# A change to a kernel

A Trainium2 kernel in raw Bass. Each change is traced through the code before it is run; then its result is given, and at the end why.

## The inputs

From the reference program:

~~~python
D_MODEL = 1024
BATCH = 1
SEQ = 2048
DEPTH = 1
DEC_BATCH = 8
DEC_SEQ = 4
PAST_LEN = 16384
PAGE_SIZE = 128
S5_WIDTH = D_MODEL // 2
S5_GROUP = 16
S5_GROUPS = S5_WIDTH // S5_GROUP
S5_STATE = 64
GLA_HEADS = 4
GLA_KEY_WIDTH = D_MODEL // 4
GLA_VAL_WIDTH = D_MODEL // 2
GLA_DK = GLA_KEY_WIDTH // GLA_HEADS
GLA_DV = GLA_VAL_WIDTH // GLA_HEADS
GLA_GATE_RANK = 16
GLA_TAU = 16.0
GLA_CHUNK = 64
D_FF = 4 * D_MODEL
EPS = 1e-6
OFF_U = 0
OFF_Q = OFF_U + S5_WIDTH
OFF_K = OFF_Q + GLA_KEY_WIDTH
OFF_V = OFF_K + GLA_KEY_WIDTH
OFF_R = OFF_V + GLA_VAL_WIDTH
OFF_A = OFF_R + GLA_VAL_WIDTH
OFF_GS = OFF_A + GLA_GATE_RANK
OFF_GG = OFF_GS + D_MODEL
IN_WIDTH = OFF_GG + D_MODEL
kernel_name = "s5_gla_gated_hybrid_step"
_drawn_inputs = setup_inputs
def setup_inputs(seed: int = 0) -> dict:
    key = jax.random.key(seed)
    ks = jax.random.split(key, 32)
    f32 = jnp.float32
    nrm = lambda i, shape, scale: jax.random.normal(ks[i], shape, f32) * scale
    n_idx = jnp.arange(S5_STATE, dtype=f32)[None, :]
    return {
        "x_prompt": nrm(0, (BATCH, SEQ, D_MODEL), 1.0),
        "x_sample": nrm(1, (DEC_BATCH, DEC_SEQ, D_MODEL), 1.0),
        "state_s5_re": nrm(2, (DEC_BATCH, S5_GROUPS, S5_STATE), 1.0),
        "state_s5_im": nrm(3, (DEC_BATCH, S5_GROUPS, S5_STATE), 1.0),
        "state_gla": nrm(4, (DEC_BATCH, GLA_HEADS, GLA_DK, GLA_DV), 0.5),
        "g_mix": 1.0 + nrm(5, (D_MODEL,), 0.02),
        "w_in": nrm(6, (D_MODEL, IN_WIDTH), D_MODEL ** -0.5),
        "lam_re": -0.5 + nrm(7, (S5_GROUPS, S5_STATE), 0.01),
        "lam_im": jnp.pi * n_idx + nrm(8, (S5_GROUPS, S5_STATE), 0.01),
        "log_dt": jax.random.uniform(ks[9], (S5_GROUPS,), f32, math.log(1e-3), math.log(1e-1)),
        "b_re": nrm(10, (S5_GROUPS, S5_STATE, S5_GROUP), (2.0 * S5_GROUP) ** -0.5),
        "b_im": nrm(11, (S5_GROUPS, S5_STATE, S5_GROUP), (2.0 * S5_GROUP) ** -0.5),
        "c_re": nrm(12, (S5_GROUPS, S5_GROUP, S5_STATE), (2.0 * S5_STATE) ** -0.5),
        "c_im": nrm(13, (S5_GROUPS, S5_GROUP, S5_STATE), (2.0 * S5_STATE) ** -0.5),
        "d_skip": nrm(14, (S5_GROUPS, S5_GROUP), 1.0),
        "w_s5_glu": nrm(15, (S5_WIDTH, S5_WIDTH), S5_WIDTH ** -0.5),
        "w_gate_up": nrm(16, (GLA_GATE_RANK, GLA_KEY_WIDTH), GLA_GATE_RANK ** -0.5),
        "b_gate": nrm(17, (GLA_KEY_WIDTH,), 0.01),
        "g_gla_norm": 1.0 + nrm(18, (GLA_DV,), 0.02),
        "w_s5_br": nrm(19, (S5_WIDTH, D_MODEL), S5_WIDTH ** -0.5),
        "w_gla_br": nrm(20, (GLA_VAL_WIDTH, D_MODEL), GLA_VAL_WIDTH ** -0.5),
        "w_out": nrm(21, (D_MODEL, D_MODEL), D_MODEL ** -0.5),
        "g_ffn": 1.0 + nrm(22, (D_MODEL,), 0.02),
        "w_ff1": nrm(23, (D_MODEL, D_FF), D_MODEL ** -0.5),
        "w_ff2": nrm(24, (D_FF, D_MODEL), D_FF ** -0.5),
        "g_final": 1.0 + nrm(25, (D_MODEL,), 0.02),
    }
def setup_inputs(seed=0):
    import zlib
    import numpy as np
    out = dict(_drawn_inputs(seed))
    spreads = {}
    factors = {'lam_re': 4.161, 'b_gate': 8.0, 'g_gla_norm': 8.0, 'g_ffn': 3.249, 'g_final': 2.777}
    for name, (base, spread) in spreads.items():
        noise = np.random.default_rng([zlib.crc32(name.encode()), seed]).standard_normal(out[name].shape)
        drawn = base * np.exp(spread * noise) if base else spread * noise
        out[name] = jnp.asarray(drawn.astype(out[name].dtype))
    for name, factor in factors.items():
        out[name] = (out[name] * factor).astype(out[name].dtype)
    return out
~~~

## The kernel

This version passes the check below. Parts that the changes do not touch are left out, as marked.

~~~python
from contextlib import ExitStack
import concourse.bass as bass
import numpy as np
from concourse import mybir
F32 = mybir.dt.float32
F32R = mybir.dt.float32r
U8 = mybir.dt.uint8
ALU = mybir.AluOpType
ACT = mybir.ActivationFunctionType
P = 128
D_MODEL = 1024
SEQ = 2048
DEC_BATCH, DEC_SEQ = 8, 4
S5_WIDTH, S5_GROUP, S5_GROUPS, S5_STATE = 512, 16, 32, 64
HEADS, DK, DV = 4, 64, 128
# ... lines 16 to 21 left out
TP = SEQ // HALVES
DS = DEC_BATCH // HALVES
DT = DS * DEC_SEQ
N = TP + DT
QS = DEC_BATCH
QT = QS * DEC_SEQ
# ... lines 28 to 30 left out
NB = [len(blocks) for blocks in BLK]
# ... lines 32 to 37 left out
J = 8
PAIRS = S5_GROUPS // 2
# ... lines 40 to 48 left out
C = 128
CHUNKS = TP // C
STEPS = [CHUNKS, CHUNKS + 1]
LEVELS = [64, 32, 16, 8, 4, 2, 1]
# ... lines 53 to 60 stand in the diff
IT_R = IT_M1 + 6
IT_M2 = IT_R + 2
# ... lines 63 to 66 left out
D_JOBS = ([("bg", m) for m in range(4)] + [("glu", m) for m in range(4)] + [("bg", 4), ("bg", 5)]
          + [("bs", 0), ("bg", 6), ("bs", 1), ("bg", 7)] + [("bs", m) for m in range(2, 8)])
# ... lines 69 to 73 left out
GATES_BACK = {2: ("gg", 2), 3: ("gs", 0), 4: ("gg", 4), 5: ("gs", 2), 6: ("gg", 6), 7: ("gs", 4), 8: ("gs", 6)}
# ... lines 75 to 81 left out
    at, step, n = JOB_AT[job[0]]
# ... lines 83 to 106 left out
    assert sum(sum(each) for each in B_EACH[_half]) == 2 * NB[_half] * len(B_JOBS)
    assert sum(C_EACH[_half]) == 2 * NB[_half] * len(C_JOBS)
PARTS = [2 * HEADS, 2 * HEADS + 1]
# ... lines 110 to 115 stand in the diff
A_E, E_W = A_G + 2 * W, 1096
A_END = A_E + E_W
Z_W = 130
# ... lines 119 to 121 left out
X_HI = [A_H, A_Z]
X_LO = [A_H1, A_O]
QKV = [A_Z, A_H1]
WORK = [A_M, A_H]
SIDE = [A_O, A_M]
S_WA, S_WH = 0, 1024
S_LOW, S_GT = 3072, [3072 + W, 0]
S_UP = [5184, 5184 + J * UC[1]]
# ... lines 130 to 137 stand in the diff
S_SMALL = 7488
W_R = S5_GROUPS * UC[1]
Q_V = 4 * W
C_SLOT = [C_W * r for r in range(CR)]
E_VTS = A_E
E_ST = [A_E + HEADS * DV + 2 * YC[1] * x for x in range(2)]
# ... lines 144 to 163 left out
SP_X, SP_OG, SP_Z5, SP_O5, SP_MG, SP_H2, SP_ALL = 0, 8, 12, 16, 20, 28, 36
# ... lines 165 to 178 left out
class Arena:
# ... lines 180 to 186 left out
    def __getitem__(self, key):
        rows, span = key
# ... lines 189 to 193 left out
def build(nc, xT, wpack, wa, wgu_d, vec_d, ident_d, masks_d, dmask_d, s5small, b_d, c_d, cbd_d, dcol_d,
# ... lines 195 to 200 left out
    with ExitStack() as ctx:
# ... lines 202 to 205 left out
        fa, ra = regions("f", F32), regions("r", F32R)
# ... lines 207 to 213 left out
        khT = sb("khT", [P, 256])
# ... lines 215 to 222 left out
        decay = sb("decay", [P, 2, 2 * QS])
# ... lines 224 to 233 left out
        ps = ctx.enter_context(nc.psum_tensor("ps", [P, 8, 512], F32))
# ... lines 235 to 243 left out
        x_landed = [sem(f"x_landed{k}") for k in range(KT_D)]
# ... lines 245 to 250 left out
        full_ready, hi_ready, split_ready = sem("full_ready"), sem("hi_ready"), sem("split_ready")
        u_pad, u_landed = sem("u_pad"), sem("u_landed")
        u_stored = [sem("u_stored0"), sem("u_stored1")]
# ... lines 254 to 268 left out
        vt_done, vt_ready, kht_done, kht_ready = sem("vt_done"), sem("vt_ready"), sem("kht_done"), sem("kht_ready")
        level_a_done, level_done, att_ready = sem("level_a_done"), sem("level_done"), sem("att_ready")
        o_done, o_read, sup_done, s_ready = sem("o_done"), sem("o_read"), sem("sup_done"), sem("s_ready")
# ... lines 272 to 284 left out
        def ft(half, at, k=0):
            return tile(fa, half, at, k)
        def rt(half, at, k=0):
            return tile(ra, half, at, k)
        def hf(half, at, k=0):
            return tile(ra, half, at, k).bitcast(F32)
        def fv(at, n):
            return fa[:, at:at + n]
# ... lines 293 to 319 left out
        def qk_chunk(half, first, c, L):
            at = QKV[half] + first * W
            return fa[:, at:at + 2 * W].rearrange("p (t n) -> p t n", t=2)[:, :, c * C:c * C + L]
        def v_chunk(half, c):
# ... lines 324 to 329 stand in the diff
            return 3 + b if n == NORM[0]["y"] else 6 + b % 2
        consts = [(ident[:, :], ident_d), (dcol[:, :], dcol_d)]
        mask_floats = [(fv(A_M, NL * 256 + 512), masks_d)]
        block = ctx.enter_context(nc.Block())
        @block.sync
        def _(sp):
            def gla_gate_back(half, m):
                sp.wait_ge(gg_stored[m % 2], (half * 4 + m // 2 + 1) * 16)
                sp.dma_start(ft(half, X_LO[half], m), gg_dram[m, :, 0:NT[half]]).then_inc(gg_landed[m], 16)
            def s5_gate_back(half, m):
                sp.wait_ge(gs_stored[m % 2], (half * 4 + m // 2 + 1) * 16)
                sp.dma_start(ft(half, X_HI[half], m), gs_dram[m, :, 0:NT[half]]).then_inc(gs_landed[m], 16)
            def first_gate_back(half):
                sp.wait_ge(gg_stored[0], (half * 4 + 1) * 16)
                sp.wait_ge(mul_ready, half * CHUNKS + STEPS[half])
                sp.dma_start(ft(half, A_G, 1), gg_dram[0, :, 0:NT[half]]).then_inc(gg_landed[0], 16)
            def branch_loads(half, n):
                if n == FIRST_GATE:
                    first_gate_back(half)
                elif n == 0:
                    sp.wait_ge(*job_used(half, ("gg", KT_D - 1)))
                    gla_gate_back(half, 1)
                elif n == 1:
                    m, yc = KT_S - 1, YC[half]
                    sp.wait_ge(yrow_read, (half + 1) * TWOS)
                    rows = fv(SIDE[half] + S_Y + m * S_YM[half], J * yc)
                    for j in range(J):
                        sp.dma_start(y_dram[half][m].rearrange("(g h) j c -> j h g c", h=S5_GROUP)[j],
                                     rows[j * 16:(j + 1) * 16, :].rearrange("p (g c) -> p g c", c=yc)).then_inc(yrow3_stored, 16)
                    sp.wait_ge(yrow3_stored, (half + 1) * 16 * J)
                    sp.dma_start(fv(SIDE[half] + S_Y + m * S_YM[half], J * yc), y_dram[half][m].rearrange("p j c -> p (j c)")
                                 ).then_inc(yperm_landed[m], 16)
                elif n in GATES_BACK:
                    kind, m = GATES_BACK[n]
                    for x in (m, m + 1):
                        if kind == "gg":
                            gla_gate_back(half, x)
# ... lines 367 to 372 stand in the diff
                for at in (0, RANK_LO):
                    sp.dma_start(wgu[at:at + RANK, :], wgu_d).then_inc(wgu_landed, 16)
                for dst, src in mask_floats:
                    sp.dma_start(dst, src).then_inc(masks_landed, 16)
                sp.dma_start(fv(SIDE[0] + S_WA, KT_D * P), wa).then_inc(wa_landed, 16)
                sp.dma_start(fv(B_C, 512), b_d).then_inc(bc_landed, 16)
                sp.dma_start(fv(B_C + 512, 512), c_d).then_inc(bc_landed, 16)
                sp.dma_start(fv(B_CBD, 1024), cbd_d).then_inc(cbd_landed, 16)
            for half in range(HALVES):
                for i in range(IT_FF * RING):
                    branch_loads(half, i - JOB_FIRST[JOB["bg", 0]] - RING)
                    k = i - JOB_FIRST[JOB["u", 1]] - RING - RAW
                    if half and 0 <= k < KT_D:
                        sp.wait_ge(y_ready, k + 1)
                        sp.dma_start(yT[0, :, k * N:k * N + TP], ft(0, X_HI[0], k)).then_inc(y_stored, 16)
# ... lines 388 to 390 left out
                    if g >= RAW:
                        sp.wait_ge(w_split[(g - RAW) % RING], (g - RAW) // RING + 1)
                    sp.dma_start(w_raw[:, g % RAW, :], wpack[LOADS[i]]).then_inc(w_landed[g % RAW], 16)
                with sp.Fori(IT_FF, ITERS) as it:
                    for s in range(RING):
                        sp.wait_ge(w_split[(s - RAW) % RING], half * ITERS + it + (1 if s >= RAW else 0))
# ... lines 397 to 399 left out
            for b, (c0, cn) in enumerate(BLK[half]):
                for k in range(0, KT_D, RING):
                    sp.wait_ge(y_ready, KT_D + 2 * b + k // RING + 1)
                    y = fv(X_HI[half] + k * W, RING * W).rearrange("p (k n) -> p k n", n=W)
                    own = min(cn, N - c0)
                    out = [yT[h, :, k * N:(k + RING) * N].rearrange("p (k n) -> p k n", n=N) for h in range(HALVES)]
                    sp.dma_start(out[half][:, :, c0:c0 + own], y[:, :, c0:c0 + own]).then_inc(y_stored, 16)
                    if own < cn:
                        sp.dma_start(out[0][:, :, TP:N], y[:, :, N:W]).then_inc(y_stored, 16)
# ... lines 409 to 427 left out
        def _(pe):
# ... lines 429 to 434 left out
            def tiles_of(half, s, k, total, wh, wl, hi, lo):
                for b, (c0, cn) in enumerate(BLK[half]):
                    ins = three(ps[:, 3 * s + b, 0:cn], wh, wl, hi(k)[:, c0:c0 + cn], lo(k)[:, c0:c0 + cn],
                                k == 0, k == total - 1)
                return ins
            def product(half, s, blocks, hi, lo):
                for n, (place, it) in enumerate(blocks):
                    pe.wait_ge(w_split[place], it + 1)
                    for q in range(4):
# ... lines 444 to 450 stand in the diff
                out = ps[:, block_bank(half, job, b), 0:cn]
                n = NB[half] * j + b
                if x == 0:
                    pe.wait_ge(dense_read[n % 2], BANK_BASE[half] + n // 2)
                place, use = (first + x) % RING, half * ITERS + (first + x) // RING + 1
                if b == 0:
# ... lines 457 to 462 stand in the diff
                    last.then_inc(w_used[place], 1)
                elif first + x == end - 1:
                    last.then_inc(dense_done, 1)
            def dense_block(half, job, b, hi, lo):
                for x in range(JOB_FIRST[JOB[job] + 1] - JOB_FIRST[JOB[job]]):
                    dense(half, job, b, x, hi, lo)
            def dense_tile(half, job, hi, lo):
                for b in range(NB[half]):
                    dense_block(half, job, b, hi, lo)
# ... lines 472 to 482 left out
            def first_pair(half, stage, it, split, hi, lo, between=None):
                for s in range(2):
                    set_free(half, s, stage, 0)
                for n in range(2):
                    for s in range(2):
                        pe.wait_ge(w_split[2 * s + n], it + 1)
                    for q in range(4):
                        k = 4 * n + q
                        if half == 0 and split == SP_X and k == 0:
                            for b, (c0, cn) in enumerate(BLK[0]):
                                pe.wait_ge(split_ready if b else first_split, 1)
# ... lines 494 to 497 left out
                        pe.wait_ge(split_ready, half * SP_ALL + split + k + 1)
# ... lines 499 to 533 left out
            def values(half, m):
                pe.wait_ge(*block_read(half, ("v", m), NB[half] - 1))
                if m >= 2:
                    pe.wait_ge(vt_ready, half * HEADS + m - 1)
# ... lines 538 to 542 left out
                for c in range(CHUNKS):
                    last = pe.transpose(ps[:, bank + c // 4, c % 4 * DV:(c % 4 + 1) * DV], fv(stage + c * C, C), ident[:, :])
                if half:
                    last = pe.transpose(ps[0:QT, bank + 2, 0:DV], fv(stage + TP, QT), ident[:, :])
                last.then_inc(vt_done, 1)
            def gla_keys(half, c):
                L = QT if c == CHUNKS else C
                n = half * CHUNKS + c
                if c == 0:
                    pe.wait_ge(vt_ready, (half + 1) * HEADS)
# ... lines 553 to 559 stand in the diff
                dec = c == CHUNKS
# ... lines 561 to 579 stand in the diff
            def gla_states(half, c):
                pe.wait_ge(s_ready, half * CHUNKS + c + 1)
                for h in range(HEADS):
                    rows, t = rows_of(h)
                    qq = SIDE[half] + S_DE[c % 2] + DE_Q + t * C
                    last = pe.matmul(ps[:, 2 + h, 384:512], fa[rows, qq:qq + C], gla_s[rows, c % 2, t, :],
                                     start=True, stop=False)
                last.then_inc(level_done, 1)
            def gla_own(half, c):
                n, vt = half * CHUNKS + c, v_chunk(half, c)
                pe.wait_ge(att_ready, n + 1)
                pe.wait_ge(s_ready, n + 2)
                for h in range(HEADS):
                    slot = SIDE[half] + S_ATT + (2 * (h % 2) + h // 2) * C
                    last = pe.matmul(ps[:, 2 + h, 384:512], fv(slot, C), fv(vt + h * DV, DV), start=False, stop=True)
                last.then_inc(o_done, 1)
            def gla_sums(half, c):
                n = half * CHUNKS + c
                pe.wait_ge(kht_ready, n + 1)
                vt = v_chunk(half, c)
# ... lines 600 to 606 stand in the diff
                pe.wait_ge(ktm_ready, 1)
                for s in range(QS):
                    for h in range(HEADS):
                        rows, t = rows_of(h)
                        kk, at = SIDE[half] + S_KTM[s // 4] + s % 4 * 256 + h * DK, (s * 2 + t) * DV
                        last = pe.matmul(ps[rows, at // 512, at % 512:at % 512 + DV], fa[0:QT, kk:kk + DK],
                                         fa[0:QT, E_VTS + h * DV:E_VTS + (h + 1) * DV], start=True, stop=True)
                last.then_inc(sup_done, 1)
            def gla_dec_outs(half):
                L, vt = QT, v_chunk(half, CHUNKS)
                pe.wait_ge(att_ready, half * CHUNKS + CHUNKS + 1)
# ... lines 618 to 622 left out
                for t in range(2):
                    for s in range(QS):
                        for h in (2 * t, 2 * t + 1):
                            rows, _ = rows_of(h)
# ... lines 627 to 646 left out
            def s5_rows(half, x):
# ... lines 648 to 655 left out
                def rows(g):
# ... lines 657 to 667 left out
            def output_columns(half, n):
                pe.wait_ge(onorm_ready, half + 1)
                pe.wait_ge(yrow_read, half * TWOS + min(n // 2, HEADS - 1) + 2)
# ... lines 671 to 674 left out
                else:
                    h, part = n // 2, n % 2
# ... lines 677 to 701 left out
            def ff_last(half):
                g, hb = FF_GROUPS - 1, X_LO[half]
                hi, lo = (lambda k: rt(half, hb, k)), (lambda k: rt(half, hb, 4 + k))
# ... lines 705 to 740 left out
            def low_rank(half):
                set_free(half, 0, "gate", 0)
                pe.wait_ge(wa_split, half + 1)
                for k in range(KT_D):
                    at = SIDE[half] + S_WH + k * RANK_W
                    both, high = ra[:, at:at + RANK_W], ra[:, at:at + RANK]
                    hi, lo = rt(half, X_HI[half], k), rt(half, X_LO[half], k)
# ... lines 748 to 757 left out
            for half in range(HALVES):
# ... lines 759 to 827 left out
                for x in range(TWOS):
# ... lines 829 to 831 left out
                    for t in (2 * x, 2 * x + 1):
                        for part in c_parts(half, t):
                            dense(half, *part, x_hi, x_lo)
                        if t == 2 * x:
                            for n in PART_SETS[half][x]:
# ... lines 837 to 845 stand in the diff
                            pe.wait_ge(split_ready, half * SP_ALL + (SP_Z5 if kind == "glu" else SP_O5) + KT_S)
                        dense_tile(half, (kind, m), z_hi, z_lo)
# ... lines 848 to 872 left out
        def _(act):
# ... lines 874 to 901 left out
            def high_parts(half, first, count, src, dst, start=0):
                for k in range(start, count):
                    act.wait_ge(full_ready, full_count(half, first + k + 1))
                    act.activation(rt(half, dst, k), ft(half, src, k), ACT.Copy).then_inc(hi_ready, 1)
            def input_load(half):
                for k in range(0, KT_D, X_PIECE):
                    dst = fv(X_LO[half] + k * W, X_PIECE * W).rearrange("p (k n) -> p k n", n=W)
                    def src(h):
                        return xT[h, :, k * N:(k + X_PIECE) * N].rearrange("p (k n) -> p k n", n=N)
                    act.dma_start(dst[:, :, 0:N], src(half)).then_inc(x_landed[k], 16)
                    act.dma_start(dst[:, :, N:W], src(0)[:, :, TP:N]).then_inc(x_landed[k], 16)
            def first_input():
                for k in range(KT_D):
                    act.dma_start(ft(0, X_LO[0], k), xT[0, :, k * N:k * N + TP]).then_inc(x_landed[k], 16)
# ... lines 916 to 920 left out
            def input_norm(half):
                for k in range(KT_D):
                    if half == 0:
                        act.wait_ge(x_landed[k], 16)
                    elif k % X_PIECE == 0:
                        act.wait_ge(x_landed[k], 32 + (16 if half else 0))
# ... lines 927 to 934 left out
            def u_tile(half, m):
# ... lines 936 to 938 left out
                if m >= 2:
                    act.wait_ge(u_stored[m % 2], (half * 2 + m // 2) * 16)
                for b, (c0, cn) in enumerate(BLK[half]):
                    block_done(half, job, b)
                    pn, src = min(cn, TP - c0), ps[:, block_bank(half, job, b), 0:cn]
                    last = act.activation(up[:, :, c0 // J:(c0 + pn) // J], src[:, 0:pn].rearrange("p (c j) -> p j c", j=J),
                                          ACT.Copy)
                    if pn < cn:
                        dec = src[:, pn:cn].rearrange("p (q j) -> p j q", j=DEC_SEQ)
# ... lines 948 to 967 left out
                act.dma_start(u_dram[half][m].rearrange("p j c -> p (j c)"), fv(at, J * uc)).then_inc(u_stored[m % 2], 16)
            def low_rank_out(half):
                act.wait_ge(low_done, half + 1)
                act.activation(cols(half, fa[0:RANK_W, SIDE[half] + S_LOW:SIDE[half] + S_LOW + NT[half]]),
                               psum_cols(half, 0)[0:RANK_W], ACT.Copy).then_inc(low_ready, 1)
# ... lines 973 to 996 left out
            def s5_pairs_out(x):
# ... lines 998 to 1000 left out
                act.activation(fv(P_STAGE[x // 4] + 512 * (x % 4), 512), ps[:, 4 + x % 2, :], ACT.Copy).then_inc(p_ready, 1)
# ... lines 1002 to 1009 left out
            def value_tile(half, m, b):
                if m >= 2:
                    act.wait_ge(vt_done, half * HEADS + m - 1)
                elif b == 0:
                    act.wait_ge(u_stored[0], (half + 1) * 32)
                    act.wait_ge(u_stored[1], (half + 1) * 32)
                evac_block(half, ("v", m), b, ft(half, SIDE[half] + S_STAGE[m % 2]))
            def values_out(half, m):
                act.wait_ge(vt_done, half * HEADS + m + 1)
# ... lines 1019 to 1023 left out
                rows = fv(at, CHUNKS * HEADS * DV).rearrange("p (a c n) -> p a c n", a=2, c=4)[:, :, :, m * DV:(m + 1) * DV]
                for a in range(2):
                    last = act.activation(rows[:, a], ps[:, bank + a, :].rearrange("p (c n) -> p c n", c=4), ACT.Copy)
                if half:
                    last = act.activation(fa[0:QT, E_VTS + m * DV:E_VTS + (m + 1) * DV], ps[0:QT, bank + 2, 0:DV],
                                          ACT.Copy)
                last.then_inc(vt_ready, 1)
            def exps(half, c):
                act.wait_ge(diff_ready, half * CHUNKS + c + 1)
# ... lines 1033 to 1039 stand in the diff
            def b_out(half, c, place):
                for job, b, x in b_parts(half, c, place):
                    kind, m = job
                    if x == 0:
                        continue
                    if kind == "r":
# ... lines 1046 to 1053 left out
            def gate_out(half, m, b):
                job, stage = ("gs", m), SIDE[half] + S_STAGE[m % 2]
                if b == 0:
                    if m < 2:
                        act.wait_ge(vt_done, half * HEADS + 3 + m)
# ... lines 1059 to 1072 left out
                act.dma_start(fv(WORK[half], S5_GROUPS * uc)[j * 16:(j + 1) * 16, :].rearrange("p (g c) -> p g c", c=uc),
                              u_dram[half].rearrange("m (g h) j c -> j h (m g) c", h=S5_GROUP)[j]).then_inc(u_landed, 16)
            def keys_out(half, c):
# ... lines 1076 to 1082 stand in the diff
                act.wait_ge(o_done, n + 1)
                act.drain()
                at, dec = v_chunk(half, c), c == CHUNKS
                for h in range(HEADS):
                    x, junk = E_MS + c * HEADS + h, E_JUNK + h * DV
                    src = (ps[0:L, 4 + h % 2, 256 + h // 2 * DV:256 + (h // 2 + 1) * DV] if dec
                           else ps[:, 2 + h, 384:512])
                    act.activation(fa[0:L, junk:junk + DV], src, ACT.Square, accum_out=fa[0:L, x:x + 1])
# ... lines 1091 to 1105 left out
            def gla(half):
# ... lines 1107 to 1117 left out
                if half:
                    act.wait_ge(o_done, half * CHUNKS + CHUNKS)
                    for x in range(HALVES):
                        act.dma_start(fv(SIDE[half] + S_S0 + x * DEC_W, DEC_W), gladec_d[1 - x]).then_inc(s0_landed, 16)
# ... lines 1122 to 1136 left out
            def y_store(half, m):
                act.wait_ge(yrow_read, half * TWOS + (m + 1) * CR // 2)
                yc = YC[half]
                rows = fv(SIDE[half] + S_Y + m * S_YM[half], J * yc)
                for j in range(J):
                    act.dma_start(y_dram[half][m].rearrange("(g h) j c -> j h g c", h=S5_GROUP)[j],
                                  rows[j * 16:(j + 1) * 16, :].rearrange("p (g c) -> p g c", c=yc)).then_inc(yrow_stored, 16)
# ... lines 1144 to 1148 left out
            def s5(half):
# ... lines 1150 to 1165 left out
                if half:
                    act.wait_ge(s0_ready, 1)
                    for x in range(HALVES):
                        act.dma_start(gla_dec_out[1 - x], fv(SIDE[half] + S_S0 + x * DEC_W, DEC_W)).then_inc(s0_stored, 16)
                yc = YC[half]
                for t in range(PAIRS):
                    if t % 2 == 0:
# ... lines 1173 to 1175 left out
                        act.activation(fv(SIDE[half] + S_Y + t // CR * S_YM[half] + t % CR * 2 * yc, 4 * yc).rearrange("p (g c) -> p g c", g=4),
                                       ps[:, 0:4, 0:yc], ACT.Copy).then_inc(yrow_read, 1)
# ... lines 1178 to 1351 left out
        def _(dve):
            def tt(out, a, b, op):
                return dve.tensor_tensor(out, a, b, op)
# ... lines 1355 to 1421 left out
            def trig():
# ... lines 1423 to 1456 left out
                def times(o, a, b, n):
                    t0, t1 = (fv(B_TMP + 64 * x, PAIRS * n).rearrange("p (k t) -> p k t", k=n) for x in range(2))
                    (orr, oi), (ar, ai) = powers(o, n), powers(a, n)
                    br, bi = (x.to_broadcast([P, n, PAIRS]) for x in powers(b))
# ... lines 1461 to 1471 left out
            def s5_tables():
# ... lines 1473 to 1496 left out
                tt(q_im, q_im, tmp, ALU.subtract).then_inc(q_ready, 1)
# ... lines 1498 to 1517 left out
                for half_t in range(2):
                    t0, n = 8 * half_t, 8
                    part = [P, n, J, S5_GROUP]
# ... lines 1521 to 1555 left out
            def gate_sums(half):
                for t in range(2):
# ... lines 1558 to 1564 left out
                    spans = [(c * C, C) for c in range(CHUNKS)]
# ... lines 1566 to 1570 left out
            def halves(ap, s):
                v = ap.rearrange("p t (b two s) -> p t b two s", two=2, s=s)
                return v[:, :, :, 0, :], v[:, :, :, 1, :]
            def log_sums(c, L):
                return fa[:, A_G:A_G + 2 * W].rearrange("p (t n) -> p t n", t=2)[:, :, c * C:c * C + L]
            def diffs(half, c):
                dec = c == CHUNKS
                L, w, de = QT if dec else C, DEC_SEQ if dec else C, SIDE[half] + S_DE[c % 2]
                b = log_sums(c, L)
# ... lines 1580 to 1587 stand in the diff
                if c >= 2:
                    dve.wait_ge(o_done, half * CHUNKS + c - 1)
                tt(two(de + DE_K, L).rearrange("p t (b s) -> p t b s", s=w),
                   bb[:, :, :, w - 1:w].to_broadcast([P, 2, L // w, w]), bb, ALU.subtract)
                dve.tensor_copy(two(de + DE_Q, L), b).then_inc(diff_ready, 1)
            def products(half, c):
                dec = c == CHUNKS
                L, w, de = QT if dec else C, DEC_SEQ if dec else C, SIDE[half] + S_DE[c % 2]
                q, k = qk_chunk(half, 0, c, L), qk_chunk(half, 2, c, L)
                dve.wait_ge(exp_ready, half * CHUNKS + c + 1)
                dve.tensor_copy(decay[:, c % 2, 0:2 * L // w],
# ... lines 1599 to 1606 stand in the diff
            def weights(half, dec, some, diagonal):
                L = QT if dec else C
# ... lines 1609 to 1627 stand in the diff
                    dve.wait_ge(level_a_done, half * CHUNKS + c + 1)
                    weights(half, False, range(4), False)
                    dve.wait_ge(level_done, n0 + c + 1)
                    weights(half, False, range(4, NL), True)
                    dve.wait_ge(sup_done, n0 + c + 1)
# ... lines 1633 to 1639 stand in the diff
                        products(half, c + 1)
                    if c + 2 < STEPS[half]:
                        diffs(half, c + 2)
# ... lines 1643 to 1645 left out
                dve.memset(fv(SIDE[half] + S_ATT, HEADS * QT), 0.0)
                de, qm = SIDE[half] + S_DE[0] + DE_Q, SIDE[half] + S_QM
                dve.memset(fv(qm, 2 * QS * QT), 0.0)
                dve.drain()
                for t in range(2):
                    own = fv(qm + t * QS * QT, QS * (QT + DEC_SEQ)).rearrange("p (s n) -> p s n", s=QS)[:, :, 0:DEC_SEQ]
# ... lines 1652 to 1655 left out
                dve.wait_ge(kht_ready, n0 + CHUNKS + 1)
# ... lines 1657 to 1663 left out
                for s in range(QS):
                    for t in range(2):
                        col = (s * 2 + t) * DV
# ... lines 1667 to 1733 left out
            def times_r(half, n):
# ... lines 1735 to 1742 left out
                h, part = n // 2, n % 2
                r = r_tile(half, h)[:, 512 * part:512 * (part + 1)]
                dve.scalar_tensor_tensor(r, ps[:, n % 2, :], gain, r, ALU.mult, ALU.mult).then_inc(ocols_read, 1)
            def s5(half):
                if half == 0:
                    dve.memset(s5_carry[:, :, :], 0.0)
                    dve.drain()
                else:
                    dve.wait_ge(s5dec_landed, 32)
# ... lines 1752 to 1758 stand in the diff
                        dve.wait_ge(silu_ready, half + 1)
                    for n in PART_SETS[half][x - 1] if x else ():
                        times_r(half, n)
# ... lines 1762 to 1783 left out
            def branches(half):
# ... lines 1785 to 1804 left out
                def merge_low_block(m, b):
                    (c0, cn), y, hi, lo = (BLK[half][b], ft(half, X_LO[half], m), hf(half, WORK[half], m),
                                           rt(half, X_LO[half], m))
                    dve.wait_ge(hi_ready, half * SP_ALL + SP_MG + m + 1)
                    last = tt(lo[:, c0:c0 + cn], y[:, c0:c0 + cn], hi[:, c0:c0 + cn], ALU.subtract)
                    if b == NB[half] - 1:
                        last.then_inc(split_ready, 1)
# ... lines 1812 to 1853 left out
            def hidden(half, g, par):
                for q in range(4):
# ... lines 1856 to 1863 left out
                    tt(rt(half, hb, 4 + q), r, hf(half, hb, q), ALU.subtract).then_inc(hidden_split, 1)
# ... lines 1865 to 1873 left out
            for half in range(HALVES):
                if half == 0:
# ... lines 1876 to 1885 left out
                    for b, (c0, cn) in enumerate(BLK[0]):
                        dve.wait_ge(hi_ready if b else first_hi, 1)
                        tt(x_lo[:, c0:c0 + cn], x[:, c0:c0 + cn], x_hi[:, c0:c0 + cn], ALU.subtract
                           ).then_inc(split_ready if b else first_split, 1)
# ... lines 1890 to 1894 left out
                    for x, l in enumerate(DEC_LEVELS + [NL]):
                        L = C if l == NL else C // 2
                        src = fa[0:QT, A_M + l * 256:A_M + l * 256 + 4 * L].rearrange("p (a n) -> p a n", a=4)
# ... lines 1898 to 1927 left out
                    output_scale(half - 1)
                gate_sums(half)
# ... lines 1930 to 1941 stand in the diff
                dve.wait_ge(res_landed, (48 if half else 16) * KT_D)
                for m in range(KT_D + 1):
# ... lines 1944 to 1946 left out
                    if m:
                        k = m - 1
                        dve.wait_ge(hi_ready, half * SP_ALL + SP_H2 + k + 1)
                        dve.scalar_tensor_tensor(rt(half, SIDE[half], k), ft(half, X_HI[half], k), vec[:, V_FFN + k:V_FFN + k + 1],
                                                 hf(half, QKV[half], k), ALU.mult, ALU.subtract).then_inc(split_ready, 1)
# ... lines 1952 to 2011 left out
def lay_out(a):
    f = np.float32
    def halves(prompt, sample):
        xp = prompt.reshape(HALVES, TP, D_MODEL)
        xs = sample.reshape(HALVES, DT, D_MODEL)
        x = np.concatenate([xp, xs], axis=1)
        x = x.reshape(HALVES, N, KT_D, P).transpose(0, 3, 2, 1)
        return np.ascontiguousarray(x.reshape(HALVES, P, KT_D * N))
# ... lines 2020 to 2044 left out
    for at, g in ((V_MIX, "g_mix"), (V_FFN, "g_ffn"), (V_FIN, "g_final")):
# ... lines 2046 to 2056 left out
        out.append(np.tile(np.eye(L, dtype=bool), (1, 4)))
# ... lines 2058 to 2085 left out
def kernel(**inputs):
# ... lines 2087 to 2099 left out
    sp = got["s5_prompt"].reshape(2, S5_STATE, 2, PAIRS).transpose(2, 3, 0, 1).reshape(2, 1, S5_GROUPS, S5_STATE)
# ... lines 2101 to 2106 left out
~~~

## The check

Each version is built for the chip and then run in the instruction-level simulator with its race detector on. The run must end, and the outputs must be finite and agree with the reference within bounds. A version can fail by a data race, a semaphore race, a deadlock, NaN or inf, wrong values, a read of memory that it has not written, or a refusal by the build. The simulator fills memory that was never written with NaN and refuses most reads of bytes that still belong to an earlier tile. The race detector takes semaphore waits and drains, with what follows from them, as order. Queue order serves between TensorE's matmuls and transposes, except in the row-tile case below; on another engine it does not order a compute instruction's write after an earlier compute instruction's read, whatever the distance. It also counts as data races, when nothing orders them, two engines on one PSUM bank and 32-partition quadrant, reads included; two matmuls from different row tiles of one tiling mode into one bank and quadrant; and two Pool instructions in which different Q7 cores both read or both write the same 16 partitions, the cores being counted from each operand's start partition. A wait on an engine's compute instruction covers its earlier compute instructions. Most reads of SBUF or PSUM bytes last written under another tensor's name are refused, padding included.

## Change 1, to the kernel above

~~~diff
--- before.py
+++ after.py
@@ -53,8 +53,9 @@
 NL = len(LEVELS)
 DEC_LEVELS = [l for l, s in enumerate(LEVELS) if 2 * s <= DEC_SEQ]
 DEC_W = QS // 2 * 2 * DV
-DE_K, DE_Q = NL * 2 * C, (NL + 1) * 2 * C
-DE_W = (NL + 2) * 2 * C
+DE_L = (NL - 1) * 2 * C
+DE_K, DE_Q = DE_L + C, DE_L + 3 * C
+DE_W = DE_L + 5 * C
 IT_A = 0
 IT_GLU = IT_A + 6
 IT_M1 = IT_GLU + 1
@@ -110,6 +111,7 @@
 PART_SETS = [[[], [0, 1], [2, 3], [4, 5], [6, 7] + extra, [], [], []] for extra in ([], [8])]
 PARTS_BASE = [0, PARTS[0]]
 OG_HIGH = [11, 11, 12, 12]
+OG_LOW = [6, 6, 7, 7]
 RT = 8 * W
 A_H, A_H1, A_O, A_Z, A_M = 0, RT, 2 * RT, 3 * RT, 4 * RT
 A_G = 5 * RT
@@ -130,8 +132,9 @@
 S_STAGE = [6336, 6336 + W]
 S_R3 = 5280
 S_DE = [0, DE_W]
-S_ATT = 2 * DE_W
-S_S0, S_KTM, S_QM = DE_W, [S_STAGE[1], 0], S_ATT + HEADS * QT
+S_QQ = 2 * DE_W
+S_ATT = S_QQ + 3 * C
+S_S0, S_KTM, S_QM = DE_W, [S_STAGE[1], 0], 1024
 S_Y, S_YM = 0, [W, J * YC[1]]
 S_TMP = 4352
 S_W2 = [4352 + 260 * q for q in range(2)]
@@ -324,6 +327,10 @@
             return E_VTS if c == CHUNKS else QKV[half] + Q_V + c * HEADS * DV
         def two(at, L):
             return fv(at, 2 * L).rearrange("p (t n) -> p t n", t=2)
+        def level_at(dec, l):
+            return DE_K + 2 * QT * (1 + DEC_LEVELS.index(l)) if dec else l * 2 * C
+        def queries(half, t, L):
+            return SIDE[half] + S_QQ + t * 3 * (L // 2)
         def levels(dec):
             return DEC_LEVELS if dec else range(NL)
         def sum_bank(n, b):
@@ -367,6 +374,8 @@
                         else:
                             s5_gate_back(half, x)
             def first_loads():
+                for landed in x_landed:
+                    sp.wait_ge(landed, 16)
                 for dst, src in consts:
                     sp.dma_start(dst, src).then_inc(const_landed, 16)
                 sp.wait_ge(ones_ready, 1)
@@ -444,7 +453,7 @@
                         last = tiles_of(half, s, 4 * n + q, 4 * len(blocks), w_hi[:, place, q * P:(q + 1) * P],
                                         w_lo[:, place, q * P:(q + 1) * P], hi, lo)
                     last.then_inc(w_used[place], 1)
-            def dense(half, job, b, x, hi, lo):
+            def dense(half, job, b, x, hi, lo, part=None):
                 j = JOB[job]
                 first, end = JOB_FIRST[j], JOB_FIRST[j + 1]
                 c0, cn = BLK[half][b]
@@ -457,6 +466,8 @@
                     pe.wait_ge(w_split[place], use)
                 for q in range(4):
                     k = 4 * x + q
+                    if part is not None:
+                        pe.wait_ge(split_ready, half * SP_ALL + part + k + 1)
                     last = three(out, w_hi[:, place, q * P:(q + 1) * P], w_lo[:, place, q * P:(q + 1) * P],
                                  hi(k)[:, c0:c0 + cn], lo(k)[:, c0:c0 + cn], k == 0, k == 4 * (end - first) - 1)
                 if b == NB[half] - 1:
@@ -553,7 +564,7 @@
                 pe.wait_ge(mul_ready, n + 1)
                 pe.wait_ge(o_read, n)
                 for t in range(2):
-                    last = pe.transpose(ps[0:L, 4 + t, 256:256 + P],
+                    last = pe.transpose(ps[0:L, 2 + t, 256:256 + P],
                                         fv(SIDE[half] + S_DE[c % 2] + DE_K + t * L, L), ident[:, :])
                 last.then_inc(kht_done, 1)
             def gla_levels(half, c):
@@ -561,19 +572,22 @@
                 L, n, de = QT if dec else C, half * CHUNKS + c, SIDE[half] + S_DE[c % 2]
                 pe.wait_ge(att_ready, n)
                 for l in levels(dec):
+                    if l == NL - 1:
+                        continue
                     for h in range(HEADS):
                         rows, t = rows_of(h)
-                        col, at = l * 128 + t * (L // 2), de + l * 256 + t * L
+                        col, at = l * 128 + t * (L // 2), de + level_at(dec, l) + t * L
                         right = fa[rows, at:at + L].rearrange("p (b two s) -> p b two s", two=2, s=LEVELS[l])[:, :, 1, :]
                         last = pe.matmul(ps[0:L - LEVELS[l], 2 * (col // 512) + h % 2, col % 512:col % 512 + L // 2],
                                          fa[rows, at:at + L - LEVELS[l]], right, start=True, stop=True)
                     if l == 3:
                         last.then_inc(level_a_done, 1)
-                q, k = qk_chunk(half, 0, c, L), qk_chunk(half, 2, c, L)
+                k, w = qk_chunk(half, 2, c, L), L + L // 2
                 pe.wait_ge(kht_ready, n + 1)
                 for h in range(HEADS):
                     rows, t = rows_of(h)
-                    last = pe.matmul(ps[0:L, 4 + h % 2, t * L:t * L + L], k[rows, t, :], q[rows, t, :],
+                    at = queries(half, t, L)
+                    last = pe.matmul(ps[0:L, 4 + h % 2, t * w:t * w + w], k[rows, t, :], fa[rows, at:at + w],
                                      start=True, stop=True)
                 if dec:
                     last.then_inc(level_done, 1)
@@ -600,7 +614,7 @@
                 for h in range(HEADS):
                     rows, t = rows_of(h)
                     kk = h * DK
-                    last = pe.matmul(ps[rows, 4 + t, 256:256 + DV], khT[:, kk:kk + DK],
+                    last = pe.matmul(ps[rows, 2 + t, 256:256 + DV], khT[:, kk:kk + DK],
                                      fv(vt + h * DV, DV), start=True, stop=True)
                 last.then_inc(sup_done, 1)
             def gla_dec_sums(half):
@@ -837,9 +851,12 @@
                                 output_columns(half, n)
                 og_hi, og_lo = (lambda k: rt(half, QKV[half] + Q_V, k)), (lambda k: r_tile_lo(half, k))
                 z_hi, z_lo = (lambda k: rt(half, QKV[half], k)), (lambda k: rt(half, SIDE[half], k))
-                pe.wait_ge(split_ready, half * SP_ALL + SP_OG + HEADS)
                 for kind, m in D_JOBS:
-                    if kind == "bg":
+                    if kind == "bg" and m == 0:
+                        dense(half, ("bg", 0), 0, 0, og_hi, og_lo, SP_OG)
+                        for b in range(1, NB[half]):
+                            dense_block(half, ("bg", 0), b, og_hi, og_lo)
+                    elif kind == "bg":
                         dense_tile(half, ("bg", m), og_hi, og_lo)
                     else:
                         if m == 0:
@@ -1033,7 +1050,7 @@
                 de = SIDE[half] + S_DE[c % 2]
                 spans = [(0, DE_W)]
                 if c == CHUNKS:
-                    spans = [(l * 256, 2 * QT) for l in DEC_LEVELS] + [(DE_K, 2 * QT), (DE_Q, 2 * QT)]
+                    spans = [(DE_K, 2 * QT * len(DEC_LEVELS) + QT), (DE_Q, 2 * QT)]
                 for at, w in spans:
                     last = act.activation(fv(de + at, w), fv(de + at, w), ACT.Exp)
                 last.then_inc(exp_ready, 1)
@@ -1076,7 +1093,7 @@
                 L, n = QT if c == CHUNKS else C, half * CHUNKS + c
                 act.wait_ge(kht_done, n + 1)
                 act.wait_ge(sup_done, n)
-                act.activation(khT[0:L, :].rearrange("p (t n) -> p t n", t=2), ps[0:L, 4:6, 256:256 + P], ACT.Copy
+                act.activation(khT[0:L, :].rearrange("p (t n) -> p t n", t=2), ps[0:L, 2:4, 256:256 + P], ACT.Copy
                                ).then_inc(kht_ready, 1)
             def outs_read(half, c):
                 L, n = QT if c == CHUNKS else C, half * CHUNKS + c
@@ -1580,8 +1597,11 @@
                 for l in levels(dec):
                     s = LEVELS[l]
                     bl, br = halves(b, s)
+                    if l == NL - 1:
+                        tt(two(de + level_at(dec, l), L // 2), br[:, :, :, 0], bl[:, :, :, 0], ALU.subtract)
+                        continue
                     mid = bl[:, :, :, s - 1:s].to_broadcast([P, 2, L // (2 * s), s])
-                    left, right = halves(two(de + l * 256, L), s)
+                    left, right = halves(two(de + level_at(dec, l), L), s)
                     tt(right, br, mid, ALU.subtract)
                     tt(left, mid, bl, ALU.subtract)
                 bb = b.rearrange("p t (b s) -> p t b s", s=w)
@@ -1599,8 +1619,13 @@
                                 fv(de + DE_Q, 2 * L).rearrange("p (b s) -> p b s", s=w)[:, :, w - 1])
                 dve.drain()
                 tt(two(de + DE_K, L), two(de + DE_K, L), k, ALU.mult)
+                qq = fv(queries(half, 0, L), 3 * L).rearrange("p (t n) -> p t n", t=2)
+                dve.tensor_copy(qq[:, :, 0:L], q)
                 for l in levels(dec):
-                    left, right = halves(two(de + l * 256, L), LEVELS[l])
+                    if l == NL - 1:
+                        tt(qq[:, :, L:L + L // 2], two(de + level_at(dec, l), L // 2), halves(q, 1)[1][:, :, :, 0], ALU.mult)
+                        continue
+                    left, right = halves(two(de + level_at(dec, l), L), LEVELS[l])
                     tt(right, right, halves(q, LEVELS[l])[1], ALU.mult)
                     tt(left, left, halves(k, LEVELS[l])[0], ALU.mult)
                 tt(two(de + DE_Q, L), two(de + DE_Q, L), q, ALU.mult).then_inc(mul_ready, 1)
@@ -1609,19 +1634,24 @@
                 mk = dmask if dec else masks
                 at = SIDE[half] + S_ATT
                 att = fa[0:L, at:at + 4 * L]
+                own = ps[0:L, 4:6, 0:3 * L].rearrange("p a (t n) -> p a t n", t=2)
                 for l in some:
                     s, x = LEVELS[l], list(levels(dec)).index(l)
                     out = att.rearrange("p (a b two s) -> p a b two s", a=2, two=2, s=s)[:, :, :, 1, :]
                     m = mk[0:L, x * 2 * L:(x + 1) * 2 * L].rearrange("p (a b s) -> p a b s", a=2, s=s)
                     bank, col = 2 * (l * 128 // 512), l * 128 % 512
                     src = ps[0:L, bank:bank + 2, col:col + L].rearrange("p a (b s) -> p a b s", s=s)
+                    if l == NL - 1:
+                        out = att.rearrange("p (a t b two) -> p a t b two", a=2, t=2, two=2)[:, :, :, :, 1]
+                        m = mk[0:L, x * 2 * L:(x + 1) * 2 * L].rearrange("p (a t b) -> p a t b", a=2, t=2)
+                        src = own[:, :, :, L:L + L // 2]
                     dve.copy_predicated(out, m, src)
                     dve.drain()
                 if diagonal:
                     x = len(levels(dec)) * 2 * L
-                    dve.copy_predicated(att.rearrange("p (a n) -> p a n", a=2),
-                                        mk[0:L, x:x + 4 * L].rearrange("p (a n) -> p a n", a=2),
-                                        ps[0:L, 4:6, 0:2 * L]).then_inc(att_ready, 1)
+                    dve.copy_predicated(att.rearrange("p (a t n) -> p a t n", a=2, t=2),
+                                        mk[0:L, x:x + 4 * L].rearrange("p (a t n) -> p a t n", a=2, t=2),
+                                        own[:, :, :, 0:L]).then_inc(att_ready, 1)
             def gla(half):
                 n0 = half * CHUNKS
                 for c in range(CHUNKS):
@@ -1633,7 +1663,7 @@
                     dve.wait_ge(o_done, n0 + c)
                     for t in range(2):
                         last = dve.scalar_tensor_tensor(gla_s[:, 1 - c % 2, t, :], gla_s[:, c % 2, t, :],
-                                                        decay[:, c % 2, t:t + 1], ps[:, 4 + t, 256:256 + DV],
+                                                        decay[:, c % 2, t:t + 1], ps[:, 2 + t, 256:256 + DV],
                                                         ALU.mult, ALU.add)
                     last.then_inc(s_ready, 1)
                     if c + 1 < STEPS[half]:
@@ -1752,7 +1782,7 @@
                 for x in range(TWOS):
                     s5_two(half, x)
                     for h in range(HEADS):
-                        if x == (OG_HIGH[h] + 1) // 2:
+                        if x == OG_LOW[h]:
                             low_part(half, SP_OG + h, r_tile(half, h), hf(half, QKV[half] + Q_V, h), r_tile_lo(half, h))
                     if x == 0:
                         norm_rows(half)
@@ -1930,12 +1960,14 @@
                 if half == 0:
                     s5_kernels()
                     dve.wait_ge(tp_stored, 32)
-                dve.memset(fv(SIDE[half] + S_ATT, HEADS * C), 0.0)
                 if half == 0:
                     dve.memset(gla_s[:, 0, :, :], 0.0).then_inc(s_ready, 1)
                 diffs(half, 0)
                 diffs(half, 1)
                 products(half, 0)
+                dve.wait_ge(u_stored[0], (half + 1) * 32)
+                dve.memset(fv(SIDE[half] + S_ATT, HEADS * C), 0.0)
+                dve.drain()
                 gla(half)
                 s5(half)
                 branches(half)
~~~

### Trace

1. Hunks in order.
- Constants: DE_L=1536, DE_K=1664, DE_Q=1920, DE_W=2176 (was 2304). OG_LOW=[6,6,7,7]. S_QQ=4352, S_ATT=4736 (was 4608), S_S0=2176, S_QM=1024.
- level_at, queries: new offsets.
- first_loads: SP waits on all x_landed.
- dense: optional split_ready wait per k.
- gla_keys, gla_sums, keys_out, state update: PSUM banks 4+t become 2+t, columns 256:384.
- gla_levels: level 6 merged into the diagonal matmul, width w=L+L//2, banks 4,5.
- D_JOBS: the split_ready wait moves into the first bg block.
- exps: decode spans. diffs, products: level 6 compact, new buffer qq.
- weights: reads `own`. s5: low_part at OG_LOW.
- The S_ATT memset moves behind products(half, 0) and a u_stored[0] wait.

2. Layout for a prompt chunk. Levels 0..5 take 0:1536, level 6 takes `two(.., 64)` at 1536:1664, DE_K 1664:1920, DE_Q 1920:2176. exps covers (0, 2176), all written by diffs. qq is 3*128=384 floats at 4352:4736; queries(t=1)=4352+192, matching the (t n) view with n=192. att is 4736:5248, under S_R3=5280. With RT=8W and E_W etc. W is about 1056 (S_GT reaches 3072+W), S_UP[0]=5184. So att now overlaps S_UP[0] at 5184:5248, the u staging; this explains `dve.wait_ge(u_stored[0], (half + 1) * 32)` before the memset. Stores for m=0,2 give 32 per half, and value_tile already waits for that count, so it is reachable. That wait orders the memset after the stores' reads.

3. Decode layout, L=32, DEC_LEVELS=[5,6]. c=CHUNKS=8, de=S_DE[0]=0. level_at(5)=1664+64=1728, 64 floats to 1792; level_at(6)=1664+128=1792, 32 floats to 1824. DE_K holds 1664:1728. The exps span is (DE_K, 64*2+32=160), 1664:1824, which covers exactly these. DE_Q 1920:1984. S_QM is 1024:1536 for the memset (2*8*32=512); the `own` view for t=1 spans 1280 to 1280+288, but addresses only up to 1280+7*36+4=1536. S_KTM[1]=0 takes 0:1024. No overlap with 1664 upward. S_S0=2176 with two DEC_W of 1024 ends at 4224, below S_QQ. The exps span in decode was exp'd on ACT, and the memset of qm at 1024 overwrites level data of chunk 6, read by PE long before; closed by the o_done waits in diffs.

4. Is qq rewritten while PE reads it? qq is single-buffered. products(c+1) comes in DVE order after `dve.wait_ge(level_done, n0 + c + 1)`; level_done is incremented in gla_states, after gla_levels on PE, so the qq matmul of chunk c is covered. PE reads qq after `pe.wait_ge(mul_ready, n + 1)` in gla_keys; mul_ready sits on the last DVE instruction of products, covering the copy and the product. The two qq writes touch disjoint columns 0:L and L:L+L/2. For half 1, c=0, the area 4352:4736 was earlier S_GT (3072+W onward, about 4128:5184) used by gate_sums; the diffs region 2176:4352 already overlapped such data in the same DVE order, and the old memset at 4608:5120 overlapped it as well. The lines of gate_sums are left out.

5. The memset of att before the first weights: `dve.drain()` follows it, then copy_predicated. Closed. Previous att readers of the other half use another SIDE.

6. PSUM banks 4,5: the merged matmul writes t*192:t*192+192, columns 0:384. h%2 picks the bank and also the row tile (rows_of), so each bank holds one row tile. Decode: w=48, columns 0:96, outputs at 256:512 untouched. `own` reads 0:3L. Level 6 element [j, b]: k_j · (q_odd · exp(b_odd − b_even)), matching the old left factor exp(0)=1 times k. The old output had L−1 rows; the mask selects the same entries. Values agree.

7. Banks 2,3 now hold: levels 4,5 (columns 0:256), the transposes and sums (256:384), the outputs of heads 0,1 (384:512). The Trainium skill (PSUM) states that any two engines on one bank and quadrant collide, reads included, at disjoint columns too.
PE order per chunk c appears as keys, levels, states, sums, own. Transpose of chunk c into banks 2,3: it waits mul_ready n+1 (DVE past the state update and weights of c−1) and o_read n (ACT past outs_read of c−1). Closed.

8. ACT keys_out reads `ps[0:L, 2:4, 256:256 + P]` after kht_done n+1. PE meanwhile goes into gla_levels. It waits `att_ready, n` only, then runs levels 0..3 into banks 0,1, then l=4: col=512+t*64, bank 2*(512//512)+h%2 = 2 or 3; l=5: col=640, banks 2,3, columns 128:256. The wait `pe.wait_ge(kht_ready, n + 1)` stands after the level loop, before the bank 4,5 matmul, where it protected the old location. So nothing orders the level 4 and 5 matmuls into banks 2,3 against ACT's read of banks 2,3. Could another chain order them? PE's waits between the transpose and l=4 are att_ready n, a DVE event of chunk c−1, earlier than kht_done n+1, which ACT must see before reading. No chain from ACT's read to these matmuls exists. The driver loop is left out, but the kht_ready wait inside gla_levels shows that this is where PE first learns of the read; vt_ready and o_read come before the transposes. With c=0, half 0: kht_done=1, ACT reads partitions 0:128 of banks 2,3; PE writes ps[0:124, 2, 0:64] for l=4 with no order. Same bank, same quadrants, two engines.

9. Accumulation: gla_states starts groups in banks 2..5 columns 384:512 with start=True, stop=False; gla_own continues with start=False. If gla_sums now runs between them with start=True into banks 2,3, it clears the bits of the whole bank on its quadrants, and gla_own then overwrites the state term for heads 0,1. The old code wrote banks 4,5, where heads 2,3 keep the same groups, so the driver order must place sums before states or otherwise be safe; the order is left out and symmetric between the two placements. DVE's weights read of banks 2,3 follows level_done; sums against it depend on that same unseen order.

10. first_loads: x_landed[k] reach 16 from ACT's first_input DMAs; a later increment in input_load(1) depends on the whole first half. Reachable unless first_input waits on SP, which is not shown.

11. OG_LOW: old x=(11+1)//2=6 and (12+1)//2=6; new 6,6,7,7, TWOS=8 so x=7 exists. The split_ready order is unchanged. PE waits SP_OG+k+1 for k=0..3 in the first block, ending at SP_OG+HEADS, the old count, and later blocks follow in queue order.

12. Weighing. The layout, qq and the split waits close. The fault of step 8 arises on every prompt chunk, first at chunk 0 of half 0: an ACT read and TensorE writes on banks 2,3 in the same quadrants with no wait between them. The forecast is a PSUM bank race.

Verdict before the run: it fails with a data race (chance of passing: 14 in 100).

### Result

The version failed with a data race.

~~~text
PsumBankConflict: PSUM bank conflict (core 0): Activation READ(ps) and the earlier PE WRITE(ps) both use PSUM bank 2, partitions 0-31, and nothing orders them: the earlier instruction is PE instruction #8284 and engine Activation is only synchronized with PE instructions through #8281.
Prior Instruction I-8325 :  PE Matmult out=[dt.float32@ps_set+1168:[[4096, 30], [1, 16]]] in=[dt.float32@f_m_53_set+1762:[[8448, 64], [4, 8], [1, 2]], dt.float32@f_m_53_set+1760:[[8448, 64], [1, 30]]] start_tensor_calc=True stop_tensor_calc=True tile_size=(64, 32) tile_position=(0, 0) 
Current Instruction I-14398 : ACT Activation wait:S[sup_done]>=16 out=[dt.float32@khT_set:[[256, 32], [1, 256]]] in=[dt.float32@ps_set+1280:[[4096, 32], [512, 2], [1, 128]], 0, 1, 0] func=ActivationFunctionType.Copy  update:S[kht_ready]++1
~~~

## Trying a fix

Step 8 found this: `keys_out` reads banks 2 and 3 unordered with `gla_levels`. The message's case is decode: offset 1168 is bank 2, column 144, level 5, head 2, #8284; ACT knows only #8281, the transpose. The `kht_ready` wait must precede levels 4 and 5.

~~~diff
--- before.py
+++ after.py
@@ -575,4 +575,6 @@
                     if l == NL - 1:
                         continue
+                    if l >= 4:
+                        pe.wait_ge(kht_ready, n + 1)
                     for h in range(HEADS):
                         rows, t = rows_of(h)
@@ -584,5 +586,4 @@
                         last.then_inc(level_a_done, 1)
                 k, w = qk_chunk(half, 2, c, L), L + L // 2
-                pe.wait_ge(kht_ready, n + 1)
                 for h in range(HEADS):
                     rows, t = rows_of(h)
~~~

Levels 4 and 5 use banks 2 and 3, so both now follow ACT's read, in prompt and decode chunks; the later matmuls inherit that by queue order. The same count was already awaited in this function, and `keys_out` waits for nothing printed that the moved wait withholds, so a deadlock is unlikely. The remaining risk is a second fault in the left-out driver order or in the new memory layout. Chance of passing: 78 in 100.

The patched version passed the check.

The run confirms the cure in the simulator; it was not run on a chip. Moving the wait keeps the new banks and gives up at most the overlap of levels 4 and 5 with the read. The cause's "must precede levels 4 and 5" is shown only for the decode chunk's level 5: the failing run flagged none of the 16 prompt chunks, which are likely ordered in the left-out driver.

## Why change 1 failed

The rule is in the check and in the Trainium skill, "PSUM — Partial Sum Buffer": two engines on one bank and quadrant collide even at disjoint columns. On a chip an overlap raises an error and mostly corrupts the read (not run).

Before the change `keys_out` read banks 4 and 5, so in the decode chunk the wait after the level loop stood in front of the first matmul that could meet it.

The trace in hindsight. Right mechanism, wrong chunk. Step 8 decided it: the `kht_ready` wait sits after the bank 2 and 3 matmuls.

Step 7, "keys, levels, states, sums, own", guessed at left-out lines; `gla_sums`, which holds the same wait, likely precedes `gla_levels`. Step 8, "No chain from ACT's read to these matmuls exists", does not hold for prompt chunks: all 16 ran unflagged in the failing version. Its premise, that the wait in `gla_levels` "shows that this is where PE first learns of the read", likely fails for them too. Step 12, "on every prompt chunk, first at chunk 0 of half 0", is false: the fault is in the decode chunk, n=16, level 5, which step 8 never traced.

Step 9's doubt is settled in the simulator: the patched version keeps the sums in banks 2 and 3 with correct values. The stride 8448 in the message confirms step 2's W=1056.

To carry over. When a PSUM region moves to other banks, list every engine that uses the new banks and check that the wait which guarded the old banks, or another order that covers the same access, stands before the first access by another engine to the new banks in the same quadrants. Do this separately for each path that calls the code, such as the prompt and the decode chunk.
